# A change to a kernel

A Trainium2 kernel in raw Bass. Each change is traced through the code before it is run; then its result is given, and at the end why.

## The inputs

From the reference program:

~~~python
D_MODEL = 1024
BATCH = 1
SEQ = 512
DEPTH = 1
D_MIX = D_MODEL
A_WIDTH = D_MIX // 4
A_GROUPS = 4
A_GROUP_DIM = A_WIDTH // A_GROUPS
A_CHUNK = 128
B_WIDTH = D_MIX // 4
B_EXPAND = 64
B_HEADS = B_WIDTH // B_EXPAND
B_KDIM = B_EXPAND
B_VDIM = B_WIDTH // B_HEADS
B_FDIM = B_HEADS * B_KDIM
B_CHUNK = 128
C_WIDTH = D_MIX - A_WIDTH - B_WIDTH
C_HEAD_DIM = 64
C_HEADS = C_WIDTH // C_HEAD_DIM
C_BLOCK = 128
COL_WIDTHS = (A_WIDTH, A_WIDTH, A_WIDTH,
              B_FDIM, B_FDIM, B_WIDTH, B_WIDTH,
              C_WIDTH, C_WIDTH, C_WIDTH, C_WIDTH, C_HEADS)
D_IN = 3 * A_WIDTH + 2 * B_FDIM + 2 * B_WIDTH + 4 * C_WIDTH + C_HEADS
NORM_EPS = 1e-6
F_FLOOR = 1e-30
DEPTH_2 = 2
GRID_W = 64
BLOCK_Q = 128
EPS = 1e-6
N_BRANCH = 4
A_HEADS = 4
A_DH = 128
A_WIDTH_2 = A_HEADS * A_DH
A_CONV = 3
B_HEADS_2 = 8
B_KV = 2
B_DH = 64
B_WIDTH_2 = B_HEADS_2 * B_DH
ROPE_THETA = 10000.0
C_HEADS_2 = 8
C_DH = 64
C_WIDTH_2 = C_HEADS_2 * C_DH
C_WIN_R = 8
C_WIN_C = 16
D_HEADS = 4
def setup_inputs(seed=0):
    out = dict(first_inputs(seed))
    for name, value in second_inputs(seed + 1).items():
        if name != "x":
            out[name + "_2"] = value
    return out
def setup_inputs(seed=0):
    import zlib
    import numpy as np
    out = dict(_drawn_inputs(seed))
    spreads = {}
    factors = {'gmlp_ln_g': 8.0,
     'gmlp_ln_b': 8.0,
     'gmlp_b_s': 2.868,
     'hgrn_onorm_g': 3.458,
     'a_norm_g_2': 6.76,
     'b_qnorm_g_2': 8.0,
     'b_knorm_g_2': 8.0,
     'c_rpb_2': 51.767,
     'd_lambda_k1_2': 3.116,
     'd_subln_g_2': 4.403,
     'norm2_g_2': 2.961,
     'final_g_2': 8.186}
    for name, (base, spread) in spreads.items():
        noise = np.random.default_rng([zlib.crc32(name.encode()), seed]).standard_normal(out[name].shape)
        drawn = base * np.exp(spread * noise) if base else spread * noise
        out[name] = jnp.asarray(drawn.astype(out[name].dtype))
    for name, factor in factors.items():
        out[name] = (out[name] * factor).astype(out[name].dtype)
    return out
~~~

## The kernel

This version passes the check below. Parts that the changes do not touch are left out, as marked.

~~~python
from contextlib import ExitStack
import numpy as np
import concourse.bass as bass
from concourse import mybir
F32 = mybir.dt.float32
F32R = mybir.dt.float32r
BF16 = mybir.dt.bfloat16
U32 = mybir.dt.uint32
ACT = mybir.ActivationFunctionType
ALU = mybir.AluOpType
AX = mybir.AxisListType.X
P = 128
SEQ = 512
NT = SEQ // P
D = 1024
# ... lines 16 to 48 left out
def block1_dense():
    w, o = "w_in", "w_out"
    return {
# ... lines 52 to 54 left out
        "UV": Block("UV", w, 0, KD, 0, 512, "tok"),
        "AZ": Block("AZ", w, 0, KD, 512, 256, "tok"),
# ... lines 57 to 60 left out
        "O0": Block("O0", o, 0, KD, 0, 512, "tok", order=(4, 6, 2, 0)),
# ... lines 62 to 66 left out
def block2_dense(l):
# ... lines 68 to 78 left out
    for f, n in enumerate(FFN_COLS):
# ... lines 80 to 85 left out
ORDER1 = ["BF", "FL", "BI", "CQ", "CK", "CV", "CZ", "UV", "AZ", "O0", "O1"]
# ... lines 87 to 92 left out
ORDER2 = (["AQ", "AG", "BQ", "BKV", "AK", "AV", "G00", "G01", "CQ", "AO", "CK",
           "U00", "U01", "CV", "G10", "G11", "DQ", "U10", "U11", "DK", "G20", "G21", "DV", "U20", "U21", "G30", "G31",
           "U30", "U31", "O0", "O1"] + ffn_order())
# ... lines 96 to 120 left out
def fox_items():
    return [dict(kind="fox", h=h, t=t, comp=0, kmax=(t + 1) * P, head=h, q=(h // 2, h % 2), k=(h // 2, h % 2),
                 v=(h * DH, DH), y=h * DH) for h in range(HEADS) for t in range(NT)]
def gqa_items():
    return [dict(kind="gqa", h=h, t=t, comp=0, kmax=SEQ, head=h, q=(h // 2, h % 2), k=(h // 4, h % 2),
                 v=((h // 4) * DH, DH), y=h * DH) for h in range(HEADS) for t in range(NT)]
def nat_items():
    return [dict(kind="nat", h=h, t=t, comp=0, kmax=SEQ, head=h, q=(h // 2, h % 2), k=(h // 2, h % 2),
                 v=(h * DH, DH), y=h * DH) for h in range(HEADS) for t in range(NT)]
def diff_items():
    return [dict(kind="diff", h=h, t=t, comp=c, kmax=SEQ, head=h, q=((4 * c + h) // 2, h % 2),
                 k=((4 * c + h) // 2, h % 2), v=(h * P, P), y=h * P)
            for pair in (0, 2) for c in range(2) for h in (pair, pair + 1) for t in range(NT)]
def row_groups(items):
    return [(it["q"], it["k"]) for it in items[::NT]]
def keeps_k(items, g):
    rows = row_groups(items)
    return g >= 2 and rows[g][1] == rows[g - 2][1]
def weighs(it):
    return not (it["kind"] == "diff" and it["comp"] == 0)
def y_numbers(items, n):
    y0 = n.at("ys")
    n("ys", sum(weighs(it) for it in items))
    return [y0 + sum(weighs(it) for it in items[:s]) for s in range(len(items))]
def first_slot(it):
    return NT * (it["h"] % 2) + it["t"]
def side_groups(gates, drain=None, done=0, idle=()):
    groups = [(b, i, t) for b in gates for i in range(len(b.units)) for t in range(NT)][NT * done:]
    if drain:
        groups += [(drain, 0, t) for t in range(NT)]
# ... lines 151 to 157 stand in the diff
    blocks, units = dense_plan()
    by_name = {}
    for i, b in enumerate(blocks):
        l = 0 if i < len(ORDER1) else 1 + (i - len(ORDER1)) // len(ORDER2)
        by_name[(l, b.name)] = b
    ctx = ExitStack()
    with ctx:
        def sb(name, shape, dt=F32):
            return ctx.enter_context(nc.sbuf_tensor(name, shape, dt))
        x = sb("x", [P, NT, D])
        merged = sb("merged", [P, NT, D])
        hH = sb("hH", [P, KD, SEQ], F32R)
        hL = sb("hL", [P, KD, SEQ], F32R)
        yH = sb("yH", [P, 4, SEQ], F32R)
        yL = sb("yL", [P, 4, SEQ], F32R)
        wraw = sb("wraw", [P, RAW_SLOTS, 2 * SEQ])
        wH = sb("wH", [P, W_SLOTS, 2 * SEQ], F32R)
        wL = sb("wL", [P, W_SLOTS, 2 * SEQ], F32R)
        set1 = sb("set1", [P, 6160])
        set2 = sb("set2", [P, 6144])
        gbuf = sb("gbuf", [P, NT, D])
        ytok = sb("ytok", [P, NT, SEQ])
# ... lines 180 to 236 left out
        xn = merged
# ... lines 238 to 242 left out
        mflat = merged[:, :, :].rearrange("p t d -> p (t d)")
# ... lines 244 to 253 left out
        cube, gelu_tanh = view(set1, 0, (2, SEQ)), view(set1, 1024, (2, SEQ))
        o_flat, o_squared, v_squared = set1[:, 2048:3072], set1[:, 3072:4096], set1[:, 0:1024]
        bank = [ctx.enter_context(nc.psum_tensor(f"bank{i}", [P, SEQ], F32)) for i in range(8)]
# ... lines 257 to 270 left out
        names = """
# ... lines 272 to 277 left out
            tanh_ready ropeq_ready y_ready hid_hi hid_ready
            z_ready ez_ready ln_ready lb_ready d_ready ed_ready lvl_ready lvl_done lvl_used
            ke_ready keT_done keT_read upd_done st_ready ho_done ho_read late gin gsq gin2 sq_taken
            vn_ready mix_done lam_dot lam_exp out_done a_ready y_squared low_zero
        """.split()
        S = {n: ctx.enter_context(nc.semaphore(n)) for n in names}
        landed = [S["landed0"], S["landed1"], S["landed2"]]
        free = [S[f"free{j}"] for j in range(4)]
        block = ctx.enter_context(nc.Block())
        def wsrc(b, k0, kn):
            name, _, l = b.weight.partition(":")
            w = a[name]
            w = w[int(l) if l else 0]
            return w[b.row0 + k0 * P:b.row0 + (k0 + kn) * P, b.col0:b.col0 + b.cols].rearrange(
                "(k p) n -> p k n", p=P)
        def raw_view(u):
            b, k0, kn, _ = units[u]
            return wraw[:, u % RAW_SLOTS, 0:kn * b.cols].rearrange("p (k n) -> p k n", k=kn)
        def w_views(u):
            b, k0, kn, _ = units[u]
            width = P if b.gates else b.cols
            return [w[:, u % W_SLOTS, 0:kn * width].rearrange("p (k n) -> p k n", k=kn) for w in (wH, wL)]
        def gate_parts(u):
            b = units[u][0]
            if b.cols == 8:
# ... lines 303 to 309 stand in the diff
            out = [(gflat[:, 3072:3200], a["causal"]), (gflat[:, 3200:3328], a["anti"]),
                   (nat_mask[:, :], a["nat_mask"]), (rope[:, :, :, :], a["rope"]),
                   (lbt, a["lbT"]), (bf_col[0:8, :], a["fox_bT"]), (bs_t, a["bsT"])]
            out.append((onorm, bcast_rows(a["hgrn_onorm_g"][0], DH)))
            for l in range(DEPTH):
                out += [(g_norm[1 + 2 * l], a["norm1_gT"][l]), (g_norm[2 + 2 * l], a["norm2_gT"][l]),
                        (g_conv[l], a["convT"][l]), (g_bias[l][0:GATE_ROWS, :], a["gate_biasT"][l]),
                        (g_anorm[l], a["a_normT"][l]), (g_sub[l], a["sublnT"][l]),
                        (g_q[l], bcast_rows(a["b_qnorm_g_2"][l], DH)), (g_k[l], bcast_rows(a["b_knorm_g_2"][l], DH))]
                for i, n in enumerate(("d_lambda_q1_2", "d_lambda_k1_2", "d_lambda_q2_2", "d_lambda_k2_2")):
                    out.append((gflat[:, (4 * l + i) * DH:(4 * l + i + 1) * DH], bcast_rows(a[n][l], DH)))
            out.append((view(tflat, 0, (LEVELS + 1, P)), a["level_masks"]))
            return out
        loads = small_loads()
        CONSTS = 16 * len(loads)
        @block.sync
        def _(sp):
            n = Count()
            for t in range(NT):
                sp.dma_start(x[:, t, :], a["x"][0, t * P:(t + 1) * P, :]).then_inc(S[f"x_tile{t}"], 16)
            sp.dma_start(ident[:, :], a["ident"]).then_inc(S["ident_norm"], 16)
            sp.dma_start(g_norm[0], a["norm_gT"]).then_inc(S["ident_norm"], 16)
# ... lines 332 to 347 left out
        def _(pool):
# ... lines 349 to 356 left out
            for i, name in enumerate(("gmlp_ln_g", "gmlp_ln_b")):
# ... lines 358 to 360 left out
            pool.wait_ge(S["y_ready"], 1)
            pool.dma_start(yflat[:, 0:D], bcast_rows(a["final_norm_g"], D)).then_inc(S["gp_step"], 16)
            for l in range(DEPTH):
                gqa0 = 32 + 96 * l
                nat0, diff0 = gqa0 + 32, gqa0 + 64
                def zero_halves(after):
                    zeros(by_name[(l + 1, after)])
# ... lines 368 to 385 left out
        def _(pe):
# ... lines 387 to 411 left out
            def dense(l, name, fresh=0, between=None, start=0, stop=None, each=None):
                b = by_name[(l, name)]
                chunk = n.at("tp") - fresh
                for i, (_, kn) in list(enumerate(b.units))[start:stop]:
                    chunk += kn
                    if fresh:
                        pe.wait_ge(S["tp_free"], chunk)
                    for t in range(b.banks):
                        group(b, i, t)
                        if each and (i, t) in each:
                            each[i, t]()
                    if between:
                        between(i)
            def transposes(src, chunks, ready, count, each=0):
                if count:
                    pe.wait_ge(S[ready], n(ready, count))
                for k in chunks if isinstance(chunks, tuple) else range(chunks):
                    if each:
                        pe.wait_ge(S[ready], n(ready, each))
                    i = n("tp") - 1
                    if i >= TR_BANKS:
                        pe.wait_ge(S["tp_free"], i - TR_BANKS + 1)
                    for t in range(NT):
                        mm = pe.transpose(bank[SC + i % TR_BANKS][:, t * P:(t + 1) * P], src[:, t, k * P:(k + 1) * P],
                                          ident[:, :])
                    mm.then_inc(S["tp_done"], 1)
# ... lines 438 to 440 left out
            def softmax(items, v, side):
                i0 = n("items", len(items)) - len(items)
                nth_y = y_numbers(items, n)
                kind = items[0]["kind"]
                biased = kind in ("nat", "diff")
                pe.wait_ge(S["tp_free"], n.at("tp"))
                pe.wait_ge(S["low_zero"], n("low_zero"))
                for s in range(max(len(items) + 3, len(side))):
                    if s < len(items):
# ... lines 450 to 460 left out
                        mm = pe.matmul(dst[:, 0:kmax], q_split[slot][:, tok], k_low[slot][:, 0:kmax], start=False,
                                       stop=kind != "fox")
                        if kind == "fox":
# ... lines 464 to 468 left out
                    if s < len(side) and side[s]:
                        group(*side[s])
                    if 2 <= s < len(items) + 2 and weighs(items[s - 2]):
                        it, y = items[s - 2], nth_y[s - 2]
                        if kind == "diff":
# ... lines 474 to 496 left out
            def mlstm(l, side):
                i0 = 32 * l
                for s in range(36):
# ... lines 500 to 516 left out
                    if s < len(side):
                        group(*side[s])
                    if c >= 1:
                        i, h, back = i0 + s - 4, (c - 1) // 2, (c - 1) % 2
                        pe.wait_ge(S["p_done"], i0 + 4 * c)
                        if s == 4:
                            evacuated(by_name[(l + 1, "AV")])
# ... lines 524 to 540 left out
                    mm.then_inc(S["keT_done"], 1)
            def hgrn_updates():
                pe.wait_ge(S["keT_read"], 2)
                for m in range(3):
                    for g in range(2):
                        mm = pe.matmul(bank[SC + m // 2][:, (2 * (m % 2) + g) * P:(2 * (m % 2) + g + 1) * P],
                                       keT[:, m, g, :], vi[:, m, g * P:(g + 1) * P], start=True, stop=True)
                    mm.then_inc(S["upd_done"], 1)
            def hgrn_level(lev):
                def level():
                    if lev == 0:
                        pe.wait_ge(S["st_ready"], 1)
                    if lev < LEVELS:
                        pe.wait_ge(S["lvl_ready"], lev + 1)
                    both = scaled[lev % 2].rearrange("p (g t) -> p g t", g=2)
                    ql, kl = (both, both) if lev < LEVELS else (qs, ks)
                    for h in range(4):
                        if lev:
                            pe.wait_ge(S["lvl_used"], 4 * (lev - 1) + h + 1)
                        r = slice(DH * (h % 2), DH * (h % 2) + DH)
                        for m in range(NT):
                            tok = slice(m * P, (m + 1) * P)
                            mm = pe.matmul(bank[SC + h][:, tok], kl[r, h // 2, tok], ql[r, h // 2, tok], start=True,
# ... lines 564 to 572 stand in the diff
                    dst = [bank[SC + 2 * (m % 2) + h % 2][:, (h // 2) * DH:(h // 2 + 1) * DH] for h in range(4)]
                    for h in range(4):
                        mm = pe.matmul(dst[h], ssc[:, h, m, :], vi[:, m, h * DH:(h + 1) * DH], start=True, stop=m == 0)
                        if m:
                            r = slice(DH * (h % 2), DH * (h % 2) + DH)
                            mm = pe.matmul(dst[h], qe[r, h // 2, tok], states[r, m - 1, h // 2, :],
                                           start=False, stop=True)
                    mm.then_inc(S["ho_done"], 1)
            def gmlp():
                pe.wait_ge(S["vn_ready"], 1)
                pe.wait_ge(S["tp_free"], n.at("tp"))
                for g in range(4):
                    mm = pe.matmul(bank[TP + g // 2][:, (g % 2) * 256:(g % 2) * 256 + 256],
                                   gflat[:, g * P:(g + 1) * P], vv[:, :, g * DH:(g + 1) * DH], start=True, stop=True)
                    mm.then_inc(S["mix_done"], 1)
            pe.wait_ge(S["ident_norm"], 32)
            xn_transposes()
            dense(0, "BF", KD)
            for name in ("FL", "BI", "CQ"):
                dense(0, name)
# ... lines 593 to 600 stand in the diff
            pe.wait_ge(S["ho_read"], 2 * NT)
            softmax(fox_items(), v2, fox_side)
            pe.wait_ge(S["y_done"], n.at("ys"))
            transposes(merged, (4, 5, 6, 7), None, 0)
            transposes(merged, (2, 3), "y_ready", 1)
# ... lines 606 to 614 stand in the diff
                def B(*names):
                    return [by_name[(L, name)] for name in names]
                xn_transposes()
                dense(L, "AQ", KD)
                dense(L, "AG")
                dense(L, "BQ")
                dense(L, "BKV")
                pe.wait_ge(S["rows_ready"], l + 1)
                for t in range(NT):
                    for w, row in enumerate((row_w, row_m)):
                        mm = pe.transpose(bank[TP][:, (2 * t + w) * GATE_ROWS:(2 * t + w + 1) * GATE_ROWS],
                                          row[:, t * P:(t + 1) * P], ident[0:GATE_ROWS, 0:GATE_ROWS])
                mm.then_inc(S["rowt_done"], 1)
                dense(L, "AK")
                def b_transposes(i):
                    if i == 1:
                        pe.wait_ge(S["rowt_read"], l + 1)
                        transposes(qraw, 4, "ropeq_ready", NT)
                    elif i == 2:
                        transposes(kraw, 1, None, 0)
                dense(L, "AV", between=b_transposes)
                pe.wait_ge(S["tp_free"], n.at("tp"))
                mlstm(l, side_groups(B("G00", "G01"), B("CQ")[0]))
# ... lines 638 to 640 left out
                transposes(ytok, 4, "y_ready", NT)
# ... lines 642 to 664 left out
                transposes(ytok, 4, "y_ready", 0, each=1)
                dense(L, "U30", 4)
                dense(L, "U31")
                transposes(merged, (0, 1, 2, 3), "y_ready", NT)
                transposes(merged, (4, 5, 6, 7), "y_ready", NT)
                dense(L, "O0", KD)
# ... lines 671 to 678 left out
        def _(act):
# ... lines 680 to 702 left out
            def dense(l, name, evac=None, between=None, start=0, stop=None):
                b = by_name[(l, name)]
                for i in list(range(len(b.units)))[start:stop]:
                    split(b.first_unit + i + LOOK)
                    if between:
                        between(i)
                if evac:
                    for t in range(b.banks):
                        ready(b, t)
                        evac(b, t)
# ... lines 713 to 716 left out
            taken = []
            tanh_out = [sbufPT]
            def scratch_free():
                if len(taken) >= 2:
                    b, t = taken[-2]
                    act.wait_ge(free[t], b.nth[t] + 1)
            def tanh_half(b, t, cols):
                scratch_free()
                src = bank[t][:, cols]
                A(tanh_out[0][:, len(taken) % 2, 0:src.shape[1]], src, ACT.Tanh, scale=0.5).then_inc(S["tanh_ready"], 1)
                taken.append((b, t))
# ... lines 728 to 750 left out
            def hi_chunks(chunks, dst, scale):
                for k in chunks if isinstance(chunks, tuple) else range(chunks):
# ... lines 753 to 755 left out
            def gates(side, s):
                if s < len(side) and side[s]:
                    b, i, t = side[s]
# ... lines 759 to 765 left out
            def split_rows(items, g, q, k, blocks=(), after=None):
# ... lines 767 to 775 left out
                ins = A(q_split[g % 2][r, :], q[r, qi, :], ACT.Copy,
                        scale=1.0 if items[0]["kind"] in ("nat", "diff") else SCALE)
# ... lines 778 to 786 left out
            def softmax(items, side, q=None, k=None, extra=None):
                i0 = n("items", len(items)) - len(items)
                nth_y = y_numbers(items, n)
                kind = items[0]["kind"]
                for s in range(max(len(items) + 5, len(side))):
                    if s < len(items):
                        it, i, y = items[s], i0 + s, nth_y[s]
                        act.wait_ge(S["mx_done"], i + 1)
                        kmax, bias = it["kmax"], nm[:, i % 8:i % 8 + 1]
                        if weighs(it):
                            if y >= 3:
                                act.wait_ge(S["pt_done"], y - 2)
                            if y >= 8:
                                act.wait_ge(S["y_done"], y - 7)
                            dst, total = sbufS[:, y % 3, 0:kmax], lsum[:, y % 8:y % 8 + 1]
                        else:
                            j = first_slot(it)
                            if it["h"] >= 2:
                                act.wait_ge(S["y_done"], nth_y[0] + j + 1)
                            dst, total = first_p[:, j, :], lsum0[:, j:j + 1]
                        if kind in ("nat", "diff"):
                            ins = A(dst, dst, ACT.Exp, bias=bias, scale=-1.0, accum_out=total)
                        else:
                            ins = A(dst, bank[SC + i % 2][:, 0:kmax], ACT.Exp, bias=bias, accum_out=total)
                        ins.then_inc(S["ex_done"], 1)
                    if 2 <= s < len(items) + 2 and weighs(items[s - 2]):
                        it, y = items[s - 2], nth_y[s - 2]
                        act.wait_ge(S["pt_done"], y + 1)
                        if y >= 2:
# ... lines 816 to 822 stand in the diff
                        act.wait_ge(S["y_done"], y + 1)
                        c = 4 * it["t"] + it["h"]
                        A(squared[:, c, :], ytok[:, it["t"], it["y"]:it["y"] + P], ACT.Square,
                          accum_out=st32[:, c:c + 1]).then_inc(S["y_squared"], 1)
                    if extra:
                        extra(s)
            rms(lambda t: act.wait_ge(S[f"x_tile{t}"], 16))
            for u in range(LOOK):
                split(u)
            act.wait_ge(S["ident_norm"], 32)
            hi_chunks(KD, hH, lambda k: g_norm[0][:, k:k + 1])
            def lambdas(i):
                if i == 1:
                    act.wait_ge(S["lam_dot"], 1)
                    A(lam_tmp, lam_tmp, ACT.Exp).then_inc(S["lam_exp"], 1)
                    A(lb, lb, ACT.Exp).then_inc(S["lb_ready"], 1)
            def bf_evac(b, t):
                if t < 2:
                    tanh_half(b, t, slice(0, SEQ))
            dense(0, "BF", bf_evac, between=lambdas)
            dense(0, "FL")
            def gate_exp(i):
# ... lines 845 to 862 left out
                A(decay, decay, ACT.Exp).then_inc(S["ed_ready"], 1)
            def chunk_decays(i):
                if i == 0:
                    act.wait_ge(S["d_ready"], 1)
                    A(qe, bb, ACT.Exp)
                    A(ke, ke, ACT.Exp).then_inc(S["ed_ready"], 1)
                elif i == 2:
                    act.wait_ge(S["keT_done"], 3)
                    A(gflat[:, 1024:1536], bank[TP][:, :], ACT.Copy).then_inc(S["keT_read"], 1)
                    A(gflat[:, 1536:1792], bank[PV][:, 0:256], ACT.Copy).then_inc(S["keT_read"], 1)
                elif i == 3:
                    level_decays(0)
            dense(0, "CK", copy_to(lambda t: k2[:, t, :]), between=chunk_decays)
            dense(0, "CV", copy_to(lambda t: v2[:, t, :]), between=lambda i: level_decays(i + 1))
            dense(0, "CZ", lambda b, t: tanh_half(b, t, slice(0, SEQ)),
                  between=lambda i: level_decays(i + 5) if i + 5 < LEVELS else None)
            dense(0, "UV", stop=1)
            for g in range(2):
                split_rows(fox_items(), g, q2, k2, [by_name[(0, name)] for name in ("CQ", "CK")], by_name[(0, "CK")])
            for m in range(NT):
                act.wait_ge(S["ho_done"], m + 1)
                for half in range(2):
# ... lines 885 to 891 stand in the diff
                A(gelu_tanh[:, len(taken) % 2, :], cube[:, t % 2, :], ACT.Tanh, scale=GELU_C).then_inc(
                    S["tanh_ready"], 1)
# ... lines 894 to 921 stand in the diff
            tanh_out[0] = sbufPT
            hi_chunks((4, 5, 6, 7), hH, lambda k: 0.5)
            hi_chunks((2, 3), hH, lambda k: 0.5)
            def late_chunks(i):
                if i == 2:
                    hi_chunks((0, 1), hH, lambda k: 0.5)
            dense(0, "O0", between=late_chunks)
            dense(0, "O1", between=first_half(by_name[(0, "O0")]))
            rms(after(by_name[(0, "O1")]), (1,))
            for l in range(DEPTH):
                L = l + 1
                def B(*names):
                    return [by_name[(L, name)] for name in names]
                if l == 0:
                    rms(lambda t: act.wait_ge(S["x_ready"], t + 1))
                else:
                    rms(after(by_name[(l, ffn_order()[-1])]), (1,))
                hi_chunks(KD, hH, lambda k: g_norm[1 + 2 * l][:, k:k + 1])
                dense(L, "AQ", copy_to(lambda t: q1[:, t, :]))
                dense(L, "AG")
                def conv_tanh(i):
                    slot = (n("conv_done") - 1) % 2
# ... lines 944 to 955 left out
                def q_squares(i):
                    if i == 1:
                        act.wait_ge(S["qk_ready"], 9 * l + 5)
                    if i in (1, 3):
                        for t in (i - 1, i):
                            if t >= 2:
                                act.wait_ge(S["sq_taken"], n("sq_taken"))
                            else:
                                act.wait_ge(free[t + 2], by_name[(L, "BQ")].nth[t + 2] + 1)
# ... lines 965 to 967 left out
                def squares(i):
                    if i == 0:
                        act.wait_ge(free[NT - 1], by_name[(L, "BKV")].nth[NT - 1] + 1)
# ... lines 971 to 973 left out
                    elif i == 1:
# ... lines 975 to 977 left out
                def av_between(i):
# ... lines 979 to 985 left out
                    elif i == 2:
# ... lines 987 to 1050 left out
                dense(L, "O0")
                dense(L, "O1", between=first_half(B("O0")[0]))
                rms(after(by_name[(L, "O1")]), (1,))
                hi_chunks(KD, hH, lambda k: g_norm[2 + 2 * l][:, k:k + 1])
                for name in ffn_order():
                    if name[:2] == "FG":
                        dense(L, name, lambda b, t: tanh_half(b, t, slice(0, SEQ)))
                    elif name[:2] == "FU":
# ... lines 1059 to 1065 left out
            rms(after(by_name[(DEPTH, ffn_order()[-1])]), (1,))
        @block.vector
        def _(dve):
# ... lines 1069 to 1097 left out
            def dense(l, name, evac=None, between=None, start=0, stop=None):
                b = by_name[(l, name)]
                for i in list(range(len(b.units)))[start:stop]:
                    split(b.first_unit + i + LOOK)
                    if between:
                        between(i)
                if evac:
                    for t in range(b.banks):
                        ready(b, t)
                        evac(b, t)
# ... lines 1108 to 1133 left out
            def lo_chunks(chunks, hi, lo, scale):
                for k in chunks if isinstance(chunks, tuple) else range(chunks):
# ... lines 1136 to 1141 left out
            tanh_out = [sbufPT]
            def silu(dst, src, b, t):
                dve.wait_ge(S["tanh_ready"], n("tanh_ready"))
                slot = tanhs[0] % 2
                tanhs[0] += 1
                V.scalar_tensor_tensor(out=dst, in0=tanh_out[0][:, slot, 0:src.shape[1]], scalar=1.0, in1=src,
                                       op0=ALU.add, op1=ALU.mult).then_inc(free[t], 1)
# ... lines 1149 to 1166 left out
            def split_rows(items, g, q, k):
# ... lines 1168 to 1170 left out
                if items[0]["kind"] in ("gqa", "fox"):
                    ins = V.scalar_tensor_tensor(out=q_split[g % 2][other, :], in0=q[r, qi, :], scalar=SCALE,
                                                 in1=q_split[g % 2][r, :].bitcast(F32), op0=ALU.mult, op1=ALU.subtract)
                else:
                    ins = V.tensor_tensor(q_split[g % 2][other, :], q[r, qi, :], q_split[g % 2][r, :].bitcast(F32),
                                          ALU.subtract)
                if not keeps_k(items, g):
                    ins = V.tensor_tensor(k_low[g % 2][r, :], k[r, ki, :], k_twice[g % 2][r, :].bitcast(F32),
                                          ALU.subtract)
                ins.then_inc(S["split_done"], 1)
            def first_rows(items, q, k):
                def between(i):
                    if i >= 2:
                        split_rows(items, i - 2, q, k)
                return between
            def nat_table(h, half):
                if half == 0:
                    dve.wait_ge(S[f"tab_dma{h % 2}"], n(f"tab{h % 2}", 32))
                part = tab[:, h % 2, :].rearrange("p (e k) -> p e k", e=14)[:, 7 * half:7 * half + 7, :]
                then(V.scalar_tensor_tensor(out=part, in0=part, scalar=1.0 / SCALE,
                                            in1=nat_mask[:, :].unsqueeze(1).to_broadcast([P, 7, DH]),
                                            op0=ALU.mult, op1=ALU.add))
            def softmax(l, items, side, q=None, k=None, extra=None):
                i0 = n("items", len(items)) - len(items)
# ... lines 1195 to 1201 stand in the diff
                        j = first_slot(it)
                        total = lsum0[:, j:j + 1] if it["comp"] else lsum[:, y % 8:y % 8 + 1]
                        src = bank[PV][:, 0:w]
                        dve.wait_ge(S["pv_done"], y + 1)
                        then(V.reciprocal(r, total))
                        if kind == "fox":
                            dst = merged[:, it["t"], SEQ + it["y"]:SEQ + it["y"] + w]
                            V.scalar_tensor_tensor(out=dst, in0=src, scalar=r, in1=dst, op0=ALU.mult,
                                                   op1=ALU.mult).then_inc(S["y_done"], 1)
                        else:
                            dst = ytok[:, it["t"], it["y"]:it["y"] + w]
                            V.tensor_scalar(dst, src, r, None, ALU.mult).then_inc(S["y_done"], 1)
                    if s < len(items):
                        it, i, y = items[s], i0 + s, nth_y[s]
                        kmax, lowest = it["kmax"], nm[:, i % 8:i % 8 + 1]
                        if kind == "diff" and it["comp"] == 0 and it["t"] == 0:
                            dve.wait_ge(S[f"tab_dma{it['h'] % 2}"], n(f"tab{it['h'] % 2}", 16))
                        if i >= 8:
                            dve.wait_ge(S["ex_done"], i - 7)
                        dve.wait_ge(S["sc_done"], i + 1)
                        if kind in ("nat", "diff"):
                            if weighs(it):
# ... lines 1224 to 1250 left out
                    if kind == "nat" and s % NT == 3 and s + 1 < len(items):
# ... lines 1252 to 1255 left out
                    if s < len(side) and side[s] and side[s][2] == 1:
                        b, u, _ = side[s]
                        split(b.first_unit + u + LOOK)
            def merge(l, br, half):
                gate = by_name[(l, f"G{br}{half}")]
                def evac(b, t):
                    evacuated(gate, t)
                    cols = slice(half * SEQ, (half + 1) * SEQ)
                    if br == 0:
                        V.scalar_tensor_tensor(out=merged[:, t, cols], in0=gbuf[:, t, cols], scalar=1.0,
# ... lines 1266 to 1270 left out
                    add = V.tensor_tensor(merged[:, t, cols], merged[:, t, cols], sbufS[:, t % 2, :], ALU.add)
                    if br == 3:
                        add.then_inc(S["y_ready"], 1)
# ... lines 1274 to 1282 left out
            def constants_part(i):
# ... lines 1284 to 1297 left out
                elif i == 2:
# ... lines 1299 to 1310 left out
            def bf_evac(b, t):
                if t < 2:
                    silu(qs[:, t, :], bank[t][:, :], b, t)
# ... lines 1314 to 1317 left out
            for t in range(4):
                evacuated(by_name[(0, "BF")], t)
# ... lines 1320 to 1329 left out
            def forget_gates(i):
# ... lines 1331 to 1334 left out
                elif i == 2:
                    then(V.reciprocal(gflat[:, 512:1024], gflat[:, 512:1024]))
                elif i == 3:
# ... lines 1338 to 1342 left out
            dense(0, "BI", lambda b, t: silu(merged[:, t, 256:512], bank[t][:, 256:512], b, t), between=forget_gates)
            b8 = bflat.rearrange("p (c t) -> p c t", t=P)
            def summed_gates(i):
# ... lines 1346 to 1356 left out
                elif i == 1:
# ... lines 1358 to 1364 left out
                elif i == 2:
# ... lines 1366 to 1373 left out
                elif i == 3:
# ... lines 1375 to 1414 left out
            def chunk_decays(i):
                if i == 0:
                    V.memset(yflat, 0.0)
                elif i == 1:
# ... lines 1419 to 1422 left out
                elif i == 2:
                    level_logs(0)
                elif i == 3:
# ... lines 1426 to 1433 left out
                    dve.wait_ge(S["lvl_done"], 4 * lev + h + 1)
                    if lev:
                        dve.wait_ge(S["lvl_used"], 4 * (lev - 1) + h + 1)
                    V.copy_predicated(ssc[:, h, :, :], masks[:, lev, :].bitcast(U32).unsqueeze(1).to_broadcast([P, NT, P]),
                                      bank[SC + h][:, :].rearrange("p (n t) -> p n t", n=NT)).then_inc(
                        S["lvl_used"], 1)
                if lev + 1 < LEVELS:
                    level_products(lev + 1)
            dense(0, "CV", between=hgrn_level)
            dense(0, "CZ", lambda b, t: silu(merged[:, t, 512:1024], bank[t][:, :], b, t),
                  between=lambda i: hgrn_level(4 + i))
            dense(0, "UV", stop=1)
            for g in range(2):
                split_rows(fox_items(), g, q2, k2)
            tanh_out[0] = gelu_tanh
            v_f = set1[:, 5120:6144]
            def gelu(t):
                dve.wait_ge(S["tanh_ready"], n("tanh_ready"))
                slot = tanhs[0] % 2
                tanhs[0] += 1
                V.scalar_tensor_tensor(out=uu[:, t, :], in0=gelu_tanh[:, slot, 0:256], scalar=1.0,
                                       in1=bank[t][:, 0:256], op0=ALU.add, op1=ALU.mult)
# ... lines 1456 to 1506 stand in the diff
            tanh_out[0] = sbufPT
            lo_chunks((4, 5, 6, 7), hH, hL, lambda k: 0.5)
            lo_chunks((2, 3), hH, hL, lambda k: 0.5)
            def gated_part(i):
                if i == 1:
                    for t in range(NT):
                        evacuated(by_name[(0, "AZ")], t)
                    dve.wait_ge(S["mix_done"], 4)
                    for g in range(4):
                        tmp = view(sflat, 256 * g, (NT, DH))
                        then(V.scalar_tensor_tensor(
                            out=tmp, in0=bank[TP + g // 2][:, (g % 2) * 256:(g % 2) * 256 + 256].rearrange(
                                "p (n d) -> p n d", n=NT), scalar=bs_t[:, g:g + 1], in1=uu[:, :, g * DH:(g + 1) * DH],
                            op0=ALU.add, op1=ALU.mult))
                        dst = merged[:, :, g * DH:(g + 1) * DH]
                        ins = V.scalar_tensor_tensor(out=dst, in0=tmp, scalar=0.5, in1=dst, op0=ALU.mult, op1=ALU.mult)
                    ins.then_inc(S["y_ready"], 1)
                elif i == 2:
                    lo_chunks((0, 1), hH, hL, lambda k: 0.5)
            dense(0, "O0", residual(0), between=gated_part)
            dense(0, "O1", residual(1, True))
            def to_x(sem):
# ... lines 1529 to 1535 left out
            for l in range(DEPTH):
                L = l + 1
                def B(*names):
                    return [by_name[(L, name)] for name in names]
# ... lines 1540 to 1560 left out
                def gate_rows(stage):
# ... lines 1562 to 1567 left out
                    elif stage == 1:
# ... lines 1569 to 1571 left out
                    elif stage == 2:
                        then(V.tensor_tensor(row_w, row_i, row_b, ALU.subtract))
                    elif stage == 3:
# ... lines 1575 to 1577 left out
                    elif stage == 4:
                        V.tensor_tensor(row_m, row_b, row_f, ALU.add)
                        then(V.tensor_scalar(row_nm[0:GATE_ROWS, :], row_f, -1.0, None, ALU.mult))
                    elif stage == 5:
# ... lines 1582 to 1585 left out
                def conv(c):
                    dst, name, h = heads[c]
                    evacuated(by_name[(L, name)], h)
# ... lines 1589 to 1718 left out
                def ln_scales(i):
# ... lines 1720 to 1724 left out
                    elif i == 2:
# ... lines 1726 to 1729 left out
                def ao_evac(b, t):
                    silu(ytok[:, t, :], ytok[:, t, :], b, t)
                    evacuated(b, t)
                    z, _, r = per_group(ytok[:, t, :], ytok[:, t, :], st32b[:, 4 * t:4 * t + 4], 4)
                    V.tensor_tensor(z, z, r, ALU.mult).then_inc(S["y_ready"], 1)
# ... lines 1735 to 1767 left out
                for h in range(4):
                    z = ytok[:, :, h * P:(h + 1) * P]
                    r = st32b[:, 0:16].rearrange("p (t h) -> p t h", h=4)[:, :, h:h + 1].to_broadcast([P, NT, P])
                    V.tensor_tensor(z, z, r, ALU.mult).then_inc(S["y_ready"], 1)
# ... lines 1772 to 1775 left out
                dense(L, "O0", residual(0))
# ... lines 1777 to 1779 left out
                for name in ffn_order():
                    if name[:2] == "FG":
                        dense(L, name, lambda b, t: silu(ytok[:, t, :], bank[t][:, :], b, t))
                    elif name[:2] == "FU":
# ... lines 1784 to 1856 left out
def kernel(**inputs):
# ... lines 1858 to 1861 left out
    for name, v in laid_out(inputs).items():
        arrays[f"in_{name}_dram"] = v
        aps[name] = nc.dram_tensor(f"in_{name}_dram", v.shape, mybir.dt.from_np(v.dtype), kind="ExternalInput").ap()
    out = nc.dram_tensor("out_0_dram", (1, SEQ, D), F32, kind="ExternalOutput").ap()
# ... lines 1866 to 1868 left out
~~~

## The check

Each version is built for the chip and then run in the instruction-level simulator with its race detector on. The run must end, and the outputs must be finite and agree with the reference within bounds. A version can fail by a data race, a semaphore race, a deadlock, NaN or inf, wrong values, a read of memory that it has not written, or a refusal by the build. The simulator fills memory that was never written with NaN and refuses most reads of bytes that still belong to an earlier tile. The race detector takes semaphore waits and drains, with what follows from them, as order. Queue order serves between TensorE's matmuls and transposes, except in the row-tile case below; on another engine it does not order a compute instruction's write after an earlier compute instruction's read, whatever the distance. It also counts as data races, when nothing orders them, two engines on one PSUM bank and 32-partition quadrant, reads included; two matmuls from different row tiles of one tiling mode into one bank and quadrant; and two Pool instructions in which different Q7 cores both read or both write the same 16 partitions, the cores being counted from each operand's start partition. A wait on an engine's compute instruction covers its earlier compute instructions. Most reads of SBUF or PSUM bytes last written under another tensor's name are refused, padding included.

## Change 1, to the kernel above

~~~diff
--- before.py
+++ after.py
@@ -151,7 +151,7 @@
     steps = iter(groups)
     return [None if s in idle else next(steps) for s in range(len(groups) + len(idle))]
 DIFF_IDLE = (1, 3, 17, 19)
-FOX_IDLE = (3, 7, 11, 15, 19, 23, 27, 31)
+FOX_IDLE = (0, 4, 8, 12, 16, 20, 24, 28)
 def lambda_init(l):
     return 0.8 - 0.6 * float(np.exp(-0.3 * l))
 def build(nc, a, out):
@@ -303,7 +303,9 @@
                 return [(0, 8, 0)]
             return [(0, 4, 0), (64, 4, 4), (32, 4, 8), (96, 4, 12)]
         fox_side = side_groups([by_name[(0, "UV")], by_name[(0, "AZ")]], done=1, idle=FOX_IDLE)
-        uv_end = max(s for s, g in enumerate(fox_side) if g and g[0].name == "UV")
+        uv_last, az_last = ([s for s, g in enumerate(fox_side) if g and g[0].name == name and g[1] == 3]
+                            for name in ("UV", "AZ"))
+        uv_end = uv_last[-1]
         def bcast_rows(name_ap, n):
             return bass.AP(tensor=name_ap.tensor, offset=name_ap.offset, ap=[[0, P], [1, n]])
         def small_loads():
@@ -564,9 +566,9 @@
                                            stop=True)
                         mm.then_inc(S["lvl_done"], 1)
                 return level
-            def hgrn_out():
+            def hgrn_out(*chunks):
                 pe.wait_ge(S["lvl_used"], 4 * (LEVELS + 1))
-                for m in range(NT):
+                for m in chunks:
                     if m >= 2:
                         pe.wait_ge(S["ho_read"], 2 * (m - 1))
                     tok = slice(m * P, (m + 1) * P)
@@ -593,8 +595,7 @@
             dense(0, "CK", each={(1, 3): hgrn_keys, (3, 1): hgrn_updates})
             dense(0, "CV", each={(i, 1): hgrn_level(i) for i in range(4)})
             dense(0, "CZ", each={(i, 1): hgrn_level(4 + i) for i in range(4)})
-            dense(0, "UV", stop=1)
-            hgrn_out()
+            dense(0, "UV", stop=1, each={(0, 0): lambda: hgrn_out(0, 1), (0, 2): lambda: hgrn_out(2, 3)})
             for name in ("CQ", "CK", "CV"):
                 evacuated(by_name[(0, name)])
             pe.wait_ge(S["masks_ready"], 1)
@@ -606,9 +607,7 @@
             def gated_part(i):
                 if i == 0:
                     gmlp()
-                elif i == 2:
-                    transposes(merged, (0, 1), "y_ready", 1)
-            dense(0, "O0", 6, gated_part)
+            dense(0, "O0", 6, gated_part, each={(2, 1): lambda: transposes(merged, (0, 1), "y_ready", 1)})
             dense(0, "O1")
             for l in range(DEPTH):
                 L = l + 1
@@ -816,7 +815,7 @@
                             act.wait_ge(S["pv_done"], y - 1)
                         A(sbufPT[:, y % 2, 0:it["kmax"]], bank[TP][:, 0:it["kmax"]], ACT.Copy).then_inc(S["ptev"], 1)
                     gates(side, s)
-                    if s % NT == 1 and NT < s < len(items) - NT:
+                    if s % NT == (0 if kind in ("fox", "diff") else 1) and NT <= s < len(items) - NT:
                         split_rows(items, s // NT + 1, q, k)
                     if kind == "diff" and 5 <= s < len(items) + 5 and weighs(items[s - 5]):
                         it, y = items[s - 5], nth_y[s - 5]
@@ -885,7 +884,7 @@
                     A(o_flat[:, m * 256:(m + 1) * 256].rearrange("p (g h d) -> p g h d", g=2, h=2)[:, :, half, :],
                       bank[SC + 2 * (m % 2) + half][:, 0:2 * DH].rearrange("p (g d) -> p g d", g=2),
                       ACT.Copy).then_inc(S["ho_read"], 1)
-            tanh_out[0] = gelu_tanh
+            tanh_out[0], tanh0 = gelu_tanh, len(taken)
             def gelu(b, t):
                 act.wait_ge(S["gin2"], n("gin2"))
                 scratch_free()
@@ -894,28 +893,26 @@
                 taken.append((b, t))
             def gated_mlp(s):
                 b, i, t = fox_side[s] if s < len(fox_side) and fox_side[s] else (by_name[(0, "UV")], -1, NT)
+                if s - 2 in uv_last:
+                    gelu(by_name[(0, "UV")], uv_last.index(s - 2))
                 if b.name == "UV" and i == 3:
                     ready(b, t)
                     if t >= 2:
-                        act.wait_ge(S["tanh_ready"], len(taken))
+                        act.wait_ge(S["tanh_ready"], tanh0 + t - 1)
                     else:
                         scratch_free()
                     A(cube[:, t % 2, :], bank[t][:, :], ACT.Square).then_inc(S["gsq"], 1)
-                    if t:
-                        gelu(b, t - 1)
-                if s == uv_end + 1:
-                    gelu(by_name[(0, "UV")], NT - 1)
                 if b.name == "AZ" and i == 3:
                     ready(b, t)
                     tanh_half(b, t, slice(0, 256))
                 if s == 1:
                     act.wait_ge(S["ho_read"], 2 * NT)
                     A(o_squared, o_flat, ACT.Square).then_inc(S["sq_ready"], 1)
-                elif s == uv_end + 4:
+                elif s == uv_end + 5:
                     act.wait_ge(S["ms_ready"], n("ms_ready", 2))
                     A(v_squared, vv, ACT.Square).then_inc(S["sq_ready"], 1)
                     n("sq_ready", 2)
-                elif s == uv_end + 6:
+                elif s == uv_end + 8:
                     act.wait_ge(S["ms_ready"], n("ms_ready"))
                     A(st32, st32, ACT.Sqrt).then_inc(S["sd_ready"], 1)
             softmax(fox_items(), fox_side, q2, k2, gated_mlp)
@@ -1195,7 +1192,7 @@
                 nth_y = y_numbers(items, n)
                 a0 = n.at("a_ready")
                 kind = items[0]["kind"]
-                for s in range(max(len(items) + 4, len(side))):
+                for s in range(max(len(items) + 4, len(side) + 1)):
                     if 4 <= s < len(items) + 4 and weighs(items[s - 4]):
                         it, y = items[s - 4], nth_y[s - 4]
                         w, r = it["v"][1], rs[:, y % 4:y % 4 + 1]
@@ -1456,51 +1453,50 @@
                 V.scalar_tensor_tensor(out=vv[:, t, :], in0=gelu_tanh[:, slot, 256:512], scalar=1.0,
                                        in1=bank[t][:, 256:512], op0=ALU.add, op1=ALU.mult).then_inc(free[t], 1)
             def gated_mlp(s):
-                b, i, t = fox_side[s] if s < len(fox_side) and fox_side[s] else (by_name[(0, "UV")], -1, NT)
                 v_g, _, mean = per_group(v_f, v_f, st32c[:, 0:16], 16)
                 o_g, _, r_g = per_group(o_flat, o_flat, st32b[:, 0:16], 16)
-                if b.name == "UV" and i == 3:
+                if s - 1 in uv_last:
+                    t = uv_last.index(s - 1)
                     dve.wait_ge(S["gsq"], n("gsq"))
                     then(V.tensor_scalar(cube[:, t % 2, :], cube[:, t % 2, :], GELU_A, 1.0, ALU.mult, ALU.add))
                     V.tensor_tensor(cube[:, t % 2, :], cube[:, t % 2, :], bank[t][:, :], ALU.mult).then_inc(S["gin2"], 1)
-                    if t:
-                        gelu(t - 1)
-                if b.name == "AZ" and i == 3:
-                    silu(merged[:, t, 0:256], bank[t][:, 0:256], b, t)
-                if s == 2:
+                if s - 3 in uv_last:
+                    gelu(uv_last.index(s - 3))
+                if s - 1 in az_last:
+                    t = az_last.index(s - 1)
+                    silu(merged[:, t, 0:256], bank[t][:, 0:256], by_name[(0, "AZ")], t)
+                if s == 3:
                     dve.wait_ge(S["sq_ready"], n("sq_ready"))
                     group_sums(st32[:, 0:16], o_squared, 16)
                     V.tensor_scalar(st32[:, 0:16], st32[:, 0:16], 1.0 / DH, EPS, ALU.mult, ALU.add).then_inc(
                         S["ms_ready"], 1)
-                elif s == uv_end + 1:
-                    gelu(NT - 1)
-                elif s == uv_end + 3:
+                elif s == uv_end + 4:
                     for t in range(NT):
                         evacuated(by_name[(0, "UV")], t)
                     group_sums(st32c[:, 0:16], v_f, 16)
                     then(V.tensor_scalar(st32c[:, 0:16], st32c[:, 0:16], 1.0 / DH, None, ALU.mult))
                     V.tensor_tensor(v_g, v_g, mean, ALU.subtract).then_inc(S["ms_ready"], 1)
-                elif s == uv_end + 5:
+                elif s == uv_end + 7:
                     dve.wait_ge(S["sq_ready"], n("sq_ready"))
                     group_sums(st32[:, 16:32], v_squared, 16)
                     V.tensor_scalar(st32[:, 16:32], st32[:, 16:32], 1.0 / DH, 4 * EPS, ALU.mult, ALU.add).then_inc(
                         S["ms_ready"], 1)
-                elif s == uv_end + 7:
+                elif s == uv_end + 10:
                     dve.wait_ge(S["sd_ready"], n("sd_ready"))
                     then(V.reciprocal(st32b, st32))
                     then(V.tensor_tensor(v_g, v_g, st32b[:, 16:32].unsqueeze(2).to_broadcast([P, 16, DH]), ALU.mult))
-                elif s == uv_end + 8:
+                elif s == uv_end + 11:
                     dve.wait_ge(S["gp_step"], 16 * 4)
                     then(V.tensor_tensor(gflat[:, 0:512], gflat[:, 0:512], gflat[:, 1024:1536], ALU.mult))
                     then(V.tensor_tensor(vv, vv, gflat[:, 512:768].unsqueeze(1).to_broadcast([P, NT, 256]), ALU.mult))
-                elif s == uv_end + 9:
+                elif s == uv_end + 12:
                     V.tensor_tensor(vv, vv, gflat[:, 768:1024].unsqueeze(1).to_broadcast([P, NT, 256]),
                                     ALU.add).then_inc(S["vn_ready"], 1)
-                elif s == uv_end + 10:
+                elif s == uv_end + 13:
                     then(V.tensor_tensor(o_g, o_g, r_g, ALU.mult))
-                elif s == uv_end + 11:
+                elif s == uv_end + 14:
                     then(V.tensor_tensor(o_g, o_g, onorm.unsqueeze(1).to_broadcast([P, 16, DH]), ALU.mult))
-                elif s == uv_end + 12:
+                elif s == uv_end + 15:
                     V.tensor_tensor(merged[:, :, 256:512], merged[:, :, 256:512],
                                     o_flat.rearrange("p (t d) -> p t d", t=NT), ALU.mult).then_inc(S["y_ready"], 1)
             softmax(0, fox_items(), fox_side, q2, k2, gated_mlp)
~~~

### Trace

1. Hunks in order.
 - `FOX_IDLE` moves from s=3,7,..,31 to s=0,4,..,28.
 - `uv_last`, `az_last` and `uv_end` are lists or values derived from `fox_side`.
 - PE `hgrn_out(*chunks)` is called inside UV unit 0 after t=0 (chunks 0,1) and t=2 (chunks 2,3): banks SC..SC+3, `lvl_used`, `ho_read`, `ho_done`.
 - PE transposes of `merged` chunks 0,1 move from after O0 unit 2 to after its t=1: `y_ready`, `tp_free`, `tp_done`.
 - ACT `split_rows` moves to s%4==0 for fox and diff: `q_split`, `k_twice`.
 - ACT `gated_mlp`: gelu at s-2, a new `tanh_ready` count, later statistics.
 - DVE softmax loop gets `len(side) + 1` steps.
 - DVE `gated_mlp`: cubic at s-1, gelu at s-3, AZ silu at s-1, later statistics.

2. Schedule. UV has units 1..3 left (12 groups) and AZ 16 (its unit 3 is named); with 8 idle places that gives 36 entries.
 - UV unit 1: s=1,2,3,5. Unit 2: 6,7,9,10. Unit 3: 11,13,14,15.
 - So `uv_last`=[11,13,14,15] and `uv_end`=15.
 - AZ starts at 17,18,19,21, and its unit 3 sits at 32..35, so `az_last`=[32,33,34,35].
 - Each list has four entries, so `index` returns t. The comprehension's `name` is the loop variable of the generator around it, and `fox_side` resolves in the enclosing function.

3. Do all extras get a trip? PE runs max(35,36)=36 steps, ACT max(37,36)=37, DVE max(36,37)=37. DVE's AZ t=3 silu at s=36 exists only through the `+ 1`, which is there. The last statistic is s=15+15=30. In the other kinds the extra trip meets the guards `s < len(items)`, `s < len(items) + 4` and `s < len(side)`. The softmax calls of the other kinds are left out.

4. GELU waits, in time order.
 - ACT s=11 squares t0, gsq=1. DVE s=12 waits gsq 1 and gives gin2=1.
 - ACT s=13 runs gelu 0 (gin2 1), then squares t1, gsq=2. DVE s=14 does cubic t1, then gelu 0.
 - ACT s=14 squares t2. DVE s=15 does cubic t2.
 - ACT s=15 runs gelu 1, then squares t3. DVE s=16 does cubic t3, then gelu 1.
 - ACT s=16 and 17 run gelu 2 and 3. DVE s=17 and 18 read them.
 - Is there a cycle? Each wait points to the other engine's earlier step; DVE never needs ACT's extra of its own step. ACT step s needs `mx_done` of item s, which DVE issues in step s from earlier ACT work. No cycle forms.

5. Buffer reuse in `cube` (two slots). Square t2 at s=14 overwrites slot 0, last read by ACT's own tanh 0. ACT queue order does not order that, but `act.wait_ge(S["tanh_ready"], tanh0 + t - 1)` is tanh0+1, the completion of tanh 0. For t3 it is tanh0+2, tanh 1, issued earlier in the same step. Since `len(taken)` was the former wait with the same value at those points, the base is consistent. DVE's cube accesses for t0 and t1 are covered by the gin2 waits in gelu 0 and 1.

6. `gelu_tanh` slots. gelu 2 has `taken[-2]` = gelu 0, so it waits for free[0] after UV t0, given by DVE s=14. gelu 3 waits for free[1], given by DVE s=16. gelu 0 and 1 wait for CZ t2 and t3. Square t1 now sees `taken[-2]` = CZ t3 instead of t2, a stronger wait. AZ tanh t2 at s=34 waits for AZ t0's silu at DVE s=33: earlier, no cycle.

7. Banks 0..3. ACT squares bank t after `ready`; DVE touches it only after `gsq`. PE's AZ unit 0 at s=17,18,19,21 needs UV t0..t3 freed at DVE s=14,16,17,18; each precedes the PE step that needs it. DVE s=18 needs PE only up to item 18's scores, issued ahead of the side group in PE's step 18, and nothing from PE step 21.

8. Statistics. `v_squared` shares set1 0:1024 with `cube`. ACT s=20 waits ms_ready 2, given by DVE s=19, which follows gelu 3 at s=18 and so tanh 3. DVE s=22 waits sq_ready 2 from ACT s=20. ACT s=23 waits ms_ready 3 from DVE s=22. DVE s=25 waits sd_ready. o's square at ACT s=1 feeds DVE s=3. All run forward, and vn_ready at s=27 precedes `gmlp`.

9. `hgrn_out` inside UV unit 0. PE now waits ho_read 2 and 4 before group t=3. Could ACT need that group first? ACT runs `dense(0, "UV", stop=1)`, hence a weight split at `first_unit + LOOK`, before the `ho_done` loop. If that slot were freed only by UV unit 0, this would hang; LOOK and W_SLOTS are left out. The printed softmax closes it: DVE splits `u + LOOK` at t==1, and in the starting version unit 1 ran at s=0,1,2,4. DVE blocked at s=1 on unit 1's t=3 could not supply the maxima that PE's steps up to 4 need, and that version passes. So the split needs at most an earlier unit. ACT's CZ tanh work precedes the loop as well, so ho_read 2 and 4 arrive.

10. What order was lost there? ho_done 1 no longer implies all four UV groups, hence not all CZ silus. ACT's write to `o_flat` (set1 2048:3072) needs the level readers finished: `lvl_used` = 4*(LEVELS+1) covers DVE's level work up to its last masked copy. The later CZ silus use `sbufPT`, banks and `merged`. Banks: chunk 0 uses SC, SC+1; chunk 1 SC+2, SC+3; chunks 2 and 3 wait for both halves read. Side groups write banks 0..3.

11. O0 transposes at (2,1). `y_ready` comes from DVE's `gated_part(1)`, which needs `mix_done` from unit 0's `between`: earlier. That increment follows DVE's reads of the mix banks. Unit 2 of order (4,6,2,0) reads chunks 2,3, so ACT rewriting hH chunks 0,1 does not meet it, and tp_done covers earlier PE reads. The base `chunk` is formed before the new tp counts, as needed.

12. ACT `split_rows` at s=4..24, groups 2..7. At s=4, group 2 overwrites slot 0 while items 0..3 used it. ACT already waited `mx_done` for item 4, and DVE before that waited `sc_done` 5, so item 3's matmuls are complete. The same holds at s=24 for items 20..23. The waits inside `split_rows` are left out; this closure does not need them.

13. Weighing: the riskiest new places are PE's `ho_read` wait in the middle of UV unit 0 (step 9) and the square over `cube` (`tanh0 + t - 1`). Both close. Residual doubt lies in unseen lines, chiefly Pool's waits and the other kinds' calls at the added step. The forecast is a pass.

Verdict before the run: it passes the check (chance of passing: 85 in 100).

### Result

The version passed the check. It also gave the right result on a Trainium2 chip.

## Why change 1 passed

A near version deadlocked:

~~~text
DeadlockException: Deadlock detected!
simulate(): machine quiescent with 20 timeline(s) still parked — deadlock:
  core 0 I-155: parked on SemWait { wait: SyncWait { sync_type: semaphore, id: 111, ant_name: Some("w_lo"), wait_mode: sem_ge_imm, wait_value: Some(31), wait_reg: None }, receive_overhead_ns: 0 }
  core 0 I-15939: parked on SemWait { wait: SyncWait { sync_type: semaphore, id: 158, ant_name: Some("tanh_ready"), wait_mode: sem_ge_imm, wait_value: Some(12), wait_reg: None }, receive_overhead_ns: 8 }
[cut]
~~~

From that version to this one:

~~~diff
--- before.py
+++ after.py
@@ -894,4 +894,6 @@
             def gated_mlp(s):
                 b, i, t = fox_side[s] if s < len(fox_side) and fox_side[s] else (by_name[(0, "UV")], -1, NT)
+                if s - 2 in uv_last:
+                    gelu(by_name[(0, "UV")], uv_last.index(s - 2))
                 if b.name == "UV" and i == 3:
                     ready(b, t)
@@ -901,6 +903,4 @@
                         scratch_free()
                     A(cube[:, t % 2, :], bank[t][:, :], ACT.Square).then_inc(S["gsq"], 1)
-                if s - 2 in uv_last:
-                    gelu(by_name[(0, "UV")], uv_last.index(s - 2))
                 if b.name == "AZ" and i == 3:
                     ready(b, t)
~~~

The easiest break is inside one step of ACT's `gated_mlp`. UV unit 3 runs at s=11, 13, 14, 15, so `uv_last` is [11, 13, 14, 15].

At s=15 the square of t=3 overwrites the `cube` slot that tanh 1 reads. It first waits `act.wait_ge(S["tanh_ready"], tanh0 + t - 1)`, that is tanh0+2, which only `gelu` 1 can supply. `if s - 2 in uv_last` places `gelu` 1 in that same step, 15. Standing above the square, it is already issued and the wait can be met.

The near version has the same `if` below the square. ACT then waits for an increment that its own later instruction makes, and stops.

The message fits. Instruction I-15939 is parked on `tanh_ready` at 12. The tanh count before the change of buffer is 2 (BF) + 4 (BI, from DVE's matching silus) + 4 (CZ) = 10, so tanh0+2 is 12. The earlier t=2 wait, for 11, is met even there, because `gelu` 0 is issued at s=13.

I-155, parked on `w_lo`, is likely an engine left waiting downstream; the message names no pair. The rule comes from the code: an in-order engine cannot wait on an increment that it issues later.

The trace in hindsight. The forecast was right. Step 5 decided it: the t=3 square waits tanh0+2, "tanh 1, issued earlier in the same step". This is exactly the order that the near version lacks.

Step 4's "Each wait points to the other engine's earlier step" is false. ACT's wait at s=15 is on its own tanh, in the same step, and `mx_done` for item s comes from DVE's step s. Step 5 supplies the first of these.

The other schedules and counts recount correctly. Step 9's weight-split argument rests on left-out `LOOK` and slot code and infers from the starting version's pass. Step 10's account of what guards `o_flat` also rests partly on unseen lines. The pass in the simulator and the chip's right result settle both doubts for this version.

To carry over. When software-pipelined stages on one engine are delayed by a step, list each step's order of issue, and check that every wait for an increment that the same engine makes has that increment issued above it, above all where a gap in the schedule closes.
